# A change to a kernel

A Trainium2 kernel in Tile for eight cores. Each change is traced through the code before it is run; then its result is given, and at the end why.

## The inputs

From the reference program:

~~~python
D_MODEL = 1024
BATCH = 1
SEQ = 256
DEPTH = 1
N_MIXERS = 2
ATTN_HEADS = 8
HEAD_DIM = D_MODEL // ATTN_HEADS
MOBA_BLOCK = 256
MOBA_TOPK = 3
Q_CHUNK = 16
CONV_WIDTH = 3
FFN_HIDDEN = ((-(-8 * D_MODEL // 3) + 255) // 256) * 256
RMS_EPS = 1e-6
N_ATTN_LAYERS = (DEPTH + N_MIXERS - 1) // N_MIXERS
N_CONV_LAYERS = DEPTH // N_MIXERS
kernel_name = "moba_shortconv_hybrid_trunk"
_drawn_inputs = setup_float32
def setup_float32(seed: int = 0) -> dict:
    key = jax.random.key(0)
    ks = jax.random.split(key, 12)
    D, F = D_MODEL, FFN_HIDDEN
    na, nc = N_ATTN_LAYERS, N_CONV_LAYERS
    f32 = jnp.float32
    def w(k, shape, fan_in):
        return jax.random.normal(k, shape, f32) * (fan_in ** -0.5)
    def gain(k, shape):
        return 1.0 + 0.05 * jax.random.normal(k, shape, f32)
    return {
        "x": jax.random.normal(ks[0], (BATCH, SEQ, D), f32),
        "attn_norm": gain(ks[1], (na, D)),
        "attn_w_qkv": w(ks[2], (na, D, 3 * ATTN_HEADS * HEAD_DIM), D),
        "attn_w_o": w(ks[3], (na, ATTN_HEADS * HEAD_DIM, D), ATTN_HEADS * HEAD_DIM),
        "conv_norm": gain(ks[4], (nc, D)),
        "conv_w_in": w(ks[5], (nc, D, 3 * D), D),
        "conv_w": w(ks[6], (nc, CONV_WIDTH, D), CONV_WIDTH),
        "conv_w_out": w(ks[7], (nc, D, D), D),
        "ffn_norm": gain(ks[8], (DEPTH, D)),
        "ffn_w_in": w(ks[9], (DEPTH, D, 2 * F), D),
        "ffn_w_out": w(ks[10], (DEPTH, F, D), F),
        "final_norm": gain(ks[11], (D,)),
    }
def setup_float32(seed=0):
    import zlib
    import numpy as np
    out = dict(_drawn_inputs(seed))
    spreads = {}
    factors = {'attn_norm': 2.971, 'ffn_norm': 3.823}
    for name, (base, spread) in spreads.items():
        noise = np.random.default_rng([zlib.crc32(name.encode()), seed]).standard_normal(out[name].shape)
        drawn = base * np.exp(spread * noise) if base else spread * noise
        out[name] = __import__('jax').numpy.asarray(drawn.astype(out[name].dtype))
    for name, factor in factors.items():
        out[name] = (out[name] * factor).astype(out[name].dtype)
    return out
def setup_inputs():
    return {k: jnp.asarray(v).astype(jnp.bfloat16) for k, v in setup_float32(0).items()}
~~~

## The kernel

This version passes the check below.

~~~python
import concourse.bass as bass
import concourse.tile as tile
from concourse import mybir
BF = mybir.dt.bfloat16
F32 = mybir.dt.float32
I32 = mybir.dt.int32
AF = mybir.ActivationFunctionType
OP = mybir.AluOpType
AX = mybir.AxisListType
D = 1024
S = 256
NT = 2
FC = 352
EPS = 1e-6
SCALE = 128 ** -0.5
NEG = -1e30
MESH = ("core_a", "core_b", "hbm")
def input_shard_spec():
    return {
        "attn_w_o": (None, None, MESH),
        "ffn_w_out": (None, None, MESH),
        "final_norm": (MESH,),
    }
def kernel(tc, ins, outs):
    nc = tc.nc
    x = ins["x"]
    out = outs[0]
    pid = nc.sync.partition_id()
    with (
        tc.sbuf_pool(name="w", bufs=1) as wp,
        tc.sbuf_pool(name="act", bufs=1) as ap,
        tc.sbuf_pool(name="tmp", bufs=2) as tp,
        tc.psum_pool(name="ps", bufs=6) as pp,
        tc.psum_pool(name="pt", bufs=2) as pt,
    ):
        xs = [wp.tile([128, D], BF, name=f"x{h}") for h in range(NT)]
        for h in range(NT):
            (nc.sync if h == 0 else nc.scalar).dma_start(out=xs[h][:], in_=x[0, h * 128:(h + 1) * 128, :])
        ga = wp.tile([128, 8], BF, name="ga")
        gf = wp.tile([128, 8], BF, name="gf")
        with nc.allow_non_contiguous_dma(reason="norm gains"):
            nc.scalar.dma_start(out=ga[:], in_=ins["attn_norm"][0, :].rearrange("(k p) -> p k", p=128))
            nc.scalar.dma_start(out=gf[:], in_=ins["ffn_norm"][0, :].rearrange("(k p) -> p k", p=128))
        gfin = wp.tile([128, 128], BF, name="gfin")
        nc.scalar.dma_start(out=gfin[:], in_=ins["final_norm"][:].unsqueeze(0).to_broadcast([128, 128]))
        wq = wp.tile([128, 3, 8, 128], BF, name="wq")
        wqv = ins["attn_w_qkv"][0, :, :].rearrange("(k p) c -> p k c", p=128)
        for t in range(3):
            nc.sync.dma_start(out=wq[:, t, :, :], in_=wqv[:, :, bass.ds(pid * 128 + t * D, 128)])
        xo = wp.tile([128, NT, 128], BF, name="xo")
        nc.sync.dma_start(out=xo[:], in_=x[0, :, bass.ds(pid * 128, 128)].rearrange("(h p) c -> p h c", p=128))
        wo = wp.tile([128, 8, 128], BF, name="wo")
        nc.sync.dma_start(out=wo[:], in_=ins["attn_w_o"][0, :, :].rearrange("(k p) c -> p k c", p=128))
        wi = wp.tile([128, 8, 2, FC], BF, name="wi")
        wiv = ins["ffn_w_in"][0, :, :].rearrange("(k p) c -> p k c", p=128)
        for t in range(2):
            nc.sync.dma_start(out=wi[:, :, t, :], in_=wiv[:, :, bass.ds(pid * FC + t * 2816, FC)])
        wx = wp.tile([128, 3, 8, 128], BF, name="wx")
        wxv = ins["ffn_w_out"][0, :, :].rearrange("(r f) c -> f r c", r=8)
        for j in range(3):
            n = min(128, FC - j * 128)
            nc.sync.dma_start(out=wx[:n, j, :, :], in_=wxv[j * 128:j * 128 + n, :, :])
        ident = wp.tile([128, 128], BF, name="ident")
        nc.gpsimd.memset(ident[:], 1.0)
        nc.gpsimd.affine_select(out=ident[:], in_=ident[:], pattern=[[-1, 128]], compare_op=OP.is_equal, fill=0.0,
                                base=0, channel_multiplier=1)
        mask = wp.tile([128, 128], BF, name="mask")
        nc.gpsimd.memset(mask[:], 0.0)
        nc.gpsimd.affine_select(out=mask[:], in_=mask[:], pattern=[[-1, 128]], compare_op=OP.is_ge, fill=NEG,
                                base=0, channel_multiplier=1)
        ones = wp.tile([128, 1], BF, name="ones")
        nc.vector.memset(ones[:], 1.0)
        nhalf = wp.tile([128, 1], F32, name="nhalf")
        nc.vector.memset(nhalf[:], -0.5)
        warm = wp.tile([128, 1], F32, name="warm")
        nc.scalar.activation(warm[:], nhalf[:], AF.Exp)
        gff = wp.tile([128, 8], F32, name="gff")
        nc.vector.tensor_copy(gff[:], gf[:])
        def rstd_of(dst, ss):
            v = tp.tile([128, 1], F32, name="var")
            nc.gpsimd.tensor_scalar(v[:], ss, 1.0 / D, EPS, OP.mult, OP.add)
            nc.gpsimd.tensor_tensor(dst, v[:], nhalf[:], OP.pow)
        xT = wp.tile([128, 8, S], BF, name="xT")
        for h in range(NT):
            junk = tp.tile([128, D], BF, name="junk")
            ss = tp.tile([128, 1], F32, name="ss")
            if h == 0:
                nc.scalar.activation(junk[:], xs[h][:], AF.Square, accum_out=ss[:])
            else:
                nc.vector.tensor_tensor_reduce(junk[:], xs[h][:], xs[h][:], 1.0, 0.0, OP.mult, OP.add, ss[:])
            r = tp.tile([128, 1], F32, name="r")
            rstd_of(r[:], ss[:])
            xn = tp.tile([128, D], BF, name="xn")
            nc.vector.tensor_scalar(xn[:], xs[h][:], r[:], None, OP.mult)
            tps = pt.tile([128, 8, 128], BF, name="tps")
            for k in range(8):
                nc.tensor.transpose(tps[:, k, :], xn[:, k * 128:(k + 1) * 128], ident[:])
            nc.vector.tensor_tensor(xT[:, :, h * 128:(h + 1) * 128], tps[:], ga[:].unsqueeze(2).to_broadcast([128, 8, 128]),
                                    OP.mult)
        xoT = wp.tile([128, NT, 128], BF, name="xoT")
        tps = pt.tile([128, 8, 128], BF, name="tps")
        for h in range(NT):
            nc.tensor.transpose(tps[:, h, :], xo[:, h, :], ident[:])
        nc.scalar.copy(xoT[:], tps[:, 0:2, :])
        q = wp.tile([128, S], BF, name="q")
        kk = wp.tile([128, S], BF, name="kk")
        v = wp.tile([128, NT, 128], BF, name="v")
        for t, dst in ((0, q), (1, kk)):
            acc = pp.tile([128, 512], F32, name="acc")
            for k in range(8):
                nc.tensor.matmul(acc[:, 0:S], wq[:, t, k, :], xT[:, k, :], start=k == 0, stop=k == 7)
            if t == 0:
                nc.scalar.copy(dst[:], acc[:, 0:S])
            else:
                nc.vector.tensor_copy(dst[:], acc[:, 0:S])
        for h in range(NT):
            acc = pp.tile([128, 512], F32, name="acc")
            for k in range(8):
                nc.tensor.matmul(acc[:, 0:128], xT[:, k, h * 128:(h + 1) * 128], wq[:, 2, k, :], start=k == 0, stop=k == 7)
            nc.scalar.copy(v[:, h, :], acc[:, 0:128])
        atA = [wp.tile([128, 8, 128], BF, name=f"atA{h}") for h in range(NT)]
        x1A = [wp.tile([128, 8, 128], BF, name=f"x1A{h}") for h in range(NT)]
        stA = [wp.tile([128, 8, 1], F32, name=f"stA{h}") for h in range(NT)]
        acA = [wp.tile([128, 8, 384], BF, name=f"acA{h}") for h in range(NT)]
        fiA = [wp.tile([128, 8, 65], I32, name=f"fiA{h}") for h in range(NT)]
        shared = [t[:] for t in (*atA, *x1A, *stA, *acA, *fiA)]
        with tc.collective(replica_groups=[list(range(8))], shared_outs=shared, sems=10) as cc:
            sems = list(cc.sems)
            def bcast(dst, src):
                sem = sems.pop()
                inc = cc.remote_dma_broadcast_einops(dst, src, remote_sem=sem, repeat="R p f -> S p R f")
                cc.wait_inc(sem, inc, acquire=[dst])
            for h in range(NT):
                nk = (h + 1) * 128
                sps = pp.tile([128, 512], F32, name="acc")
                if h:
                    nc.tensor.matmul(sps[:, 0:128], q[:, 128:256], kk[:, 0:128], start=True, stop=True)
                nc.tensor.matmul(sps[:, nk - 128:nk], ident[:], mask[:], start=True, stop=False)
                nc.tensor.matmul(sps[:, nk - 128:nk], q[:, h * 128:(h + 1) * 128], kk[:, nk - 128:nk], start=False, stop=True)
                mx = tp.tile([128, 1], F32, name="mx")
                nc.vector.reduce_max(mx[:], sps[:, 0:nk], axis=AX.X)
                nc.vector.tensor_scalar(mx[:], mx[:], -SCALE, None, OP.mult)
                p = tp.tile([128, 256], BF, name="p")
                sm = tp.tile([128, 1], F32, name="sm")
                nc.scalar.activation(p[:, 0:nk], sps[:, 0:nk], AF.Exp, bias=mx[:], scale=SCALE, accum_out=sm[:])
                nc.vector.reciprocal(sm[:], sm[:])
                nc.vector.tensor_scalar(p[:, 0:nk], p[:, 0:nk], sm[:], None, OP.mult)
                tps = pt.tile([128, 8, 128], BF, name="tps")
                for j in range(h + 1):
                    nc.tensor.transpose(tps[:, j, :], p[:, j * 128:(j + 1) * 128], ident[:])
                pT = tp.tile([128, 2, 128], BF, name="pT")
                nc.vector.tensor_copy(pT[:, 0:h + 1, :], tps[:, 0:h + 1, :])
                acc = pp.tile([128, 512], F32, name="acc")
                for j in range(h + 1):
                    nc.tensor.matmul(acc[:, 0:128], v[:, j, :], pT[:, j, :], start=j == 0, stop=j == h)
                at = tp.tile([128, 128], BF, name="at")
                nc.vector.tensor_copy(at[:], acc[:, 0:128])
                bcast(atA[h][:], at[:])
            for k in range(8):
                nc.vector.tensor_scalar(wi[:, k, :, :], wi[:, k, :, :], gff[:, k:k + 1], None, OP.mult)
            x1b = [None] * NT
            for h in range(NT):
                acc = pp.tile([128, 512], F32, name="acc")
                for k in range(8):
                    nc.tensor.matmul(acc[:, 0:128], wo[:, k, :], atA[h][:, k, :], start=k == 0, stop=k == 7)
                b = tp.tile([128, 128], BF, name="x1b")
                x1b[h] = b
                nc.vector.tensor_tensor(b[:], acc[:, 0:128], xoT[:, h, :], OP.add)
                bcast(x1A[h][:], b[:])
                sq = tp.tile([128, 128], BF, name="sq")
                nc.scalar.activation(sq[:], b[:], AF.Square)
                sacc = pp.tile([128, 512], F32, name="acc")
                nc.tensor.matmul(sacc[:, 0:1], sq[:], ones[:], start=True, stop=True)
                st = tp.tile([128, 1], F32, name="st")
                nc.vector.tensor_copy(st[:], sacc[:, 0:1])
                bcast(stA[h][:], st[:])
            for h in range(NT):
                g = pp.tile([128, 512], F32, name="acc")
                u = pp.tile([128, 512], F32, name="acc")
                for k in range(8):
                    nc.tensor.matmul(g[:, 0:FC], x1A[h][:, k, :], wi[:, k, 0, :], start=k == 0, stop=k == 7)
                    nc.tensor.matmul(u[:, 0:FC], x1A[h][:, k, :], wi[:, k, 1, :], start=k == 0, stop=k == 7)
                ss = tp.tile([128, 1], F32, name="ss2")
                nc.vector.reduce_sum(ss[:], stA[h][:, :, 0], axis=AX.X)
                r = tp.tile([128, 1], F32, name="r2")
                rstd_of(r[:], ss[:])
                hr = tp.tile([128, 1], F32, name="hr")
                nc.vector.tensor_scalar(hr[:], r[:], 0.5, None, OP.mult)
                hr2 = tp.tile([128, 1], F32, name="hr2")
                nc.vector.tensor_tensor(hr2[:], hr[:], r[:], OP.mult)
                t = tp.tile([128, FC], F32, name="t")
                nc.scalar.activation(t[:], g[:, 0:FC], AF.Tanh, scale=hr[:])
                a = tp.tile([128, FC], F32, name="a")
                nc.vector.scalar_tensor_tensor(a[:], t[:], 1.0, g[:, 0:FC], OP.add, OP.mult)
                b = tp.tile([128, 384], BF, name="b")
                nc.vector.scalar_tensor_tensor(b[:, 0:FC], a[:], hr2[:], u[:, 0:FC], OP.mult, OP.mult)
                nc.vector.memset(b[:, FC:384], 0.0)
                tps = pt.tile([128, 8, 128], BF, name="tps")
                for j in range(3):
                    nc.tensor.transpose(tps[:, j, :], b[:, j * 128:(j + 1) * 128], ident[:])
                bT = tp.tile([128, 384], BF, name="bT")
                nc.vector.tensor_copy(bT[:], tps[:, 0:3, :].rearrange("p j t -> p (j t)"))
                bcast(acA[h][:], bT[:])
            for h in range(NT):
                acc = pp.tile([128, 512], F32, name="acc")
                nc.tensor.matmul(acc[:, 0:128], x1b[h][:], ident[:], start=True, stop=False)
                for j in range(3):
                    n = min(128, FC - j * 128)
                    for r in range(8):
                        nc.tensor.matmul(acc[:, 0:128], acA[h][:n, r, j * 128:(j + 1) * 128], wx[:n, j, r, :],
                                         start=False, stop=j == 2 and r == 7)
                fi = tp.tile([128, 65], I32, name="fi")
                junk2 = tp.tile([128, 128], BF, name="junk2")
                nc.scalar.activation(junk2[:], acc[:, 0:128], AF.Square, accum_out=fi[:, 64:65].bitcast(F32))
                nc.vector.tensor_tensor(fi[:, 0:64].bitcast(BF), acc[:, 0:128], gfin[:], OP.mult)
                bcast(fiA[h][:], fi[:])
            for h in range(NT):
                ss = tp.tile([128, 1], F32, name="ss3")
                nc.vector.reduce_sum(ss[:], fiA[h][:, :, 64:65].bitcast(F32).rearrange("p r o -> p (r o)"), axis=AX.X)
                r = tp.tile([128, 1], F32, name="r3")
                rstd_of(r[:], ss[:])
                o = tp.tile([128, 8, 128], BF, name="o")
                nc.vector.tensor_scalar(o[:], fiA[h][:, :, 0:64].bitcast(BF), r[:], None, OP.mult)
                nc.sync.dma_start(out=out[0, h * 128:(h + 1) * 128, :], in_=o[:].rearrange("p r c -> p (r c)"))
~~~

## The check

Each version is built for the chip and then run in the instruction-level simulator with its race detector on. The run must end, and the outputs must be finite and agree with the reference within bounds. A version can fail by a data race, a semaphore race, a deadlock, NaN or inf, wrong values, a read of memory that it has not written, or a refusal by the build. The simulator fills memory that was never written with NaN and refuses most reads of bytes that still belong to an earlier tile. Tile gives a tile its slot at its first write; tiles of one tag take their slots in the order in which the code first writes them, while other ready work may be reordered; a deadlock over slots is found when the kernel is built.

## Change 1, to the kernel above

~~~diff
--- before.py
+++ after.py
@@ -7,10 +7,12 @@
 AF = mybir.ActivationFunctionType
 OP = mybir.AluOpType
 AX = mybir.AxisListType
+ET = mybir.EngineType
 D = 1024
 S = 256
 NT = 2
 FC = 352
+FJ = ((0, 128), (128, 128), (256, 96))
 EPS = 1e-6
 SCALE = 128 ** -0.5
 NEG = -1e30
@@ -19,6 +21,7 @@
     return {
         "attn_w_o": (None, None, MESH),
         "ffn_w_out": (None, None, MESH),
+        "ffn_norm": (None, MESH),
         "final_norm": (MESH,),
     }
 def kernel(tc, ins, outs):
@@ -26,27 +29,34 @@
     x = ins["x"]
     out = outs[0]
     pid = nc.sync.partition_id()
+    def after(inst, other):
+        tc.add_manual_dep(inst.ins, other.ins.name,
+                          mybir.DependencyInfo(mybir.DependencyClass.Sync, mybir.DependencyReason.DATA), reason="pace")
     with (
         tc.sbuf_pool(name="w", bufs=1) as wp,
-        tc.sbuf_pool(name="act", bufs=1) as ap,
         tc.sbuf_pool(name="tmp", bufs=2) as tp,
-        tc.psum_pool(name="ps", bufs=6) as pp,
+        tc.psum_pool(name="ps", bufs=5) as pp,
         tc.psum_pool(name="pt", bufs=2) as pt,
+        tc.psum_pool(name="pw", bufs=1) as pw,
+        tc.manual_schedule(engines={ET.PE, ET.DVE, ET.Activation, ET.Pool, ET.SP}),
     ):
+        def acc_tile():
+            return pp.tile([128, 512], F32, name="acc")
+        def tps_tile():
+            return pt.tile([128, 8, 128], BF, name="tps")
         xs = [wp.tile([128, D], BF, name=f"x{h}") for h in range(NT)]
-        for h in range(NT):
-            (nc.sync if h == 0 else nc.scalar).dma_start(out=xs[h][:], in_=x[0, h * 128:(h + 1) * 128, :])
-        ga = wp.tile([128, 8], BF, name="ga")
-        gf = wp.tile([128, 8], BF, name="gf")
-        with nc.allow_non_contiguous_dma(reason="norm gains"):
-            nc.scalar.dma_start(out=ga[:], in_=ins["attn_norm"][0, :].rearrange("(k p) -> p k", p=128))
-            nc.scalar.dma_start(out=gf[:], in_=ins["ffn_norm"][0, :].rearrange("(k p) -> p k", p=128))
-        gfin = wp.tile([128, 128], BF, name="gfin")
-        nc.scalar.dma_start(out=gfin[:], in_=ins["final_norm"][:].unsqueeze(0).to_broadcast([128, 128]))
+        gn = wp.tile([8, 128], BF, name="gn")
+        gn2 = wp.tile([1, 128], BF, name="gn2")
+        nc.sync.dma_start(out=xs[0][:], in_=x[0, 0:128, :])
+        nc.sync.dma_start(out=gn[:], in_=ins["attn_norm"][0, :].rearrange("(k p) -> k p", p=128))
+        nc.sync.dma_start(out=xs[1][:], in_=x[0, 128:256, :])
         wq = wp.tile([128, 3, 8, 128], BF, name="wq")
         wqv = ins["attn_w_qkv"][0, :, :].rearrange("(k p) c -> p k c", p=128)
-        for t in range(3):
-            nc.sync.dma_start(out=wq[:, t, :, :], in_=wqv[:, :, bass.ds(pid * 128 + t * D, 128)])
+        for c in range(2):
+            for t in range(3):
+                nc.sync.dma_start(out=wq[:, t, c * 4:c * 4 + 4, :],
+                                  in_=wqv[:, c * 4:c * 4 + 4, bass.ds(pid * 128 + t * D, 128)])
+        nc.sync.dma_start(out=gn2[:], in_=ins["ffn_norm"][0:1, :])
         xo = wp.tile([128, NT, 128], BF, name="xo")
         nc.sync.dma_start(out=xo[:], in_=x[0, :, bass.ds(pid * 128, 128)].rearrange("(h p) c -> p h c", p=128))
         wo = wp.tile([128, 8, 128], BF, name="wo")
@@ -55,11 +65,24 @@
         wiv = ins["ffn_w_in"][0, :, :].rearrange("(k p) c -> p k c", p=128)
         for t in range(2):
             nc.sync.dma_start(out=wi[:, :, t, :], in_=wiv[:, :, bass.ds(pid * FC + t * 2816, FC)])
+        gfin = wp.tile([128, 128], BF, name="gfin")
+        nc.sync.dma_start(out=gfin[:], in_=ins["final_norm"][:].unsqueeze(0).to_broadcast([128, 128]))
         wx = wp.tile([128, 3, 8, 128], BF, name="wx")
         wxv = ins["ffn_w_out"][0, :, :].rearrange("(r f) c -> f r c", r=8)
-        for j in range(3):
-            n = min(128, FC - j * 128)
-            nc.sync.dma_start(out=wx[:n, j, :, :], in_=wxv[j * 128:j * 128 + n, :, :])
+        def load_wx(j, q, dep):
+            f0, n = FJ[j]
+            d = nc.sync.dma_start(out=wx[:n, j, q * 4:q * 4 + 4, :], in_=wxv[f0:f0 + n, q * 4:q * 4 + 4, :])
+            after(d, dep)
+        zer = wp.tile([128, 512], BF, name="zer")
+        nc.vector.memset(zer[:], 0.0)
+        ones = wp.tile([128, 1], BF, name="ones")
+        nc.vector.memset(ones[:], 1.0)
+        nhalf = wp.tile([128, 2], F32, name="nhalf")
+        nc.vector.memset(nhalf[:], -0.5)
+        epst = wp.tile([128, 1], F32, name="epst")
+        nc.vector.memset(epst[:], EPS)
+        warm = wp.tile([128, 1], F32, name="warm")
+        nc.scalar.activation(warm[:], epst[:], AF.Exp)
         ident = wp.tile([128, 128], BF, name="ident")
         nc.gpsimd.memset(ident[:], 1.0)
         nc.gpsimd.affine_select(out=ident[:], in_=ident[:], pattern=[[-1, 128]], compare_op=OP.is_equal, fill=0.0,
@@ -68,157 +91,195 @@
         nc.gpsimd.memset(mask[:], 0.0)
         nc.gpsimd.affine_select(out=mask[:], in_=mask[:], pattern=[[-1, 128]], compare_op=OP.is_ge, fill=NEG,
                                 base=0, channel_multiplier=1)
-        ones = wp.tile([128, 1], BF, name="ones")
-        nc.vector.memset(ones[:], 1.0)
-        nhalf = wp.tile([128, 1], F32, name="nhalf")
-        nc.vector.memset(nhalf[:], -0.5)
-        warm = wp.tile([128, 1], F32, name="warm")
-        nc.scalar.activation(warm[:], nhalf[:], AF.Exp)
-        gff = wp.tile([128, 8], F32, name="gff")
-        nc.vector.tensor_copy(gff[:], gf[:])
-        def rstd_of(dst, ss):
-            v = tp.tile([128, 1], F32, name="var")
-            nc.gpsimd.tensor_scalar(v[:], ss, 1.0 / D, EPS, OP.mult, OP.add)
-            nc.gpsimd.tensor_tensor(dst, v[:], nhalf[:], OP.pow)
+        identf = wp.tile([128, 128], F32, name="identf")
+        nc.gpsimd.tensor_copy(identf[:], ident[:])
+        wps = pw.tile([128, 512], F32, name="wps")
+        def spin(n, cols=512):
+            for _ in range(n):
+                nc.tensor.matmul(wps[:, 0:cols], zer[:, 0:128], zer[:, 0:cols], start=True, stop=True)
+        spin(8)
+        g9 = wp.tile([128, 9], F32, name="g9")
+        ss = wp.tile([128, 2], F32, name="ss")
         xT = wp.tile([128, 8, S], BF, name="xT")
+        tx = [None, None]
         for h in range(NT):
+            tx[h] = tps_tile()
+            for k in range(8):
+                nc.tensor.transpose(tx[h][:, k, :], xs[h][:, k * 128:(k + 1) * 128], ident[:])
+            if h == 0:
+                gps = pw.tile([128, 16], BF, name="gps", tag="wps")
+                nc.tensor.transpose(gps[:, 0:8], gn[:], ident[0:8, 0:8])
+                nc.vector.tensor_copy(g9[:, 0:8], gps[:, 0:8])
             junk = tp.tile([128, D], BF, name="junk")
-            ss = tp.tile([128, 1], F32, name="ss")
-            if h == 0:
-                nc.scalar.activation(junk[:], xs[h][:], AF.Square, accum_out=ss[:])
-            else:
-                nc.vector.tensor_tensor_reduce(junk[:], xs[h][:], xs[h][:], 1.0, 0.0, OP.mult, OP.add, ss[:])
-            r = tp.tile([128, 1], F32, name="r")
-            rstd_of(r[:], ss[:])
-            xn = tp.tile([128, D], BF, name="xn")
-            nc.vector.tensor_scalar(xn[:], xs[h][:], r[:], None, OP.mult)
-            tps = pt.tile([128, 8, 128], BF, name="tps")
-            for k in range(8):
-                nc.tensor.transpose(tps[:, k, :], xn[:, k * 128:(k + 1) * 128], ident[:])
-            nc.vector.tensor_tensor(xT[:, :, h * 128:(h + 1) * 128], tps[:], ga[:].unsqueeze(2).to_broadcast([128, 8, 128]),
-                                    OP.mult)
-        xoT = wp.tile([128, NT, 128], BF, name="xoT")
-        tps = pt.tile([128, 8, 128], BF, name="tps")
+            nc.scalar.activation(junk[:], xs[h][:], AF.Square, accum_out=ss[:, h:h + 1])
+            n = 8 if h == 0 else 6
+            nc.vector.tensor_tensor(xT[:, 0:n, h * 128:(h + 1) * 128], tx[h][:, 0:n, :],
+                                    g9[:, 0:n].unsqueeze(2).to_broadcast([128, n, 128]), OP.mult)
+            for k in range(n, 8):
+                nc.scalar.activation(xT[:, k, h * 128:(h + 1) * 128], tx[h][:, k, :], AF.Copy, scale=g9[:, k:k + 1])
+        r = wp.tile([128, 2], F32, name="r")
+        var = wp.tile([128, 2], F32, name="var")
+        nc.gpsimd.tensor_scalar(var[:], ss[:], 1.0 / D, EPS, OP.mult, OP.add)
+        nc.gpsimd.tensor_tensor(r[:], var[:], nhalf[:], OP.pow)
+        sr = wp.tile([128, 2], F32, name="sr")
+        nc.gpsimd.tensor_scalar(sr[:], r[:], SCALE, None, OP.mult)
+        nsr = wp.tile([128, 2], F32, name="nsr")
+        nc.gpsimd.tensor_scalar(nsr[:], r[:], -SCALE, None, OP.mult)
+        qa, ka = acc_tile(), acc_tile()
+        va = [acc_tile(), acc_tile()]
+        rb = wp.tile([128, S], F32, name="rb")
+        for c in range(2):
+            for t, dst in ((0, qa), (1, ka)):
+                for k in range(c * 4, c * 4 + 4):
+                    nc.tensor.matmul(dst[:, 0:S], wq[:, t, k, :], xT[:, k, :], start=k == 0, stop=k == 7)
+            for h in range(NT):
+                for k in range(c * 4, c * 4 + 4):
+                    nc.tensor.matmul(va[h][:, 0:128], xT[:, k, h * 128:(h + 1) * 128], wq[:, 2, k, :], start=k == 0, stop=k == 7)
+            if c == 0:
+                rps = acc_tile()
+                for h in range(NT):
+                    nc.tensor.matmul(rps[:, h * 128:(h + 1) * 128], r[:, h:h + 1].to_broadcast([128, 128]), identf[:],
+                                     start=True, stop=True)
+                nc.scalar.copy(rb[:], rps[:, 0:S])
+        q = wp.tile([128, S], F32, name="q")
+        kk = wp.tile([128, S], F32, name="kk")
+        v = wp.tile([128, NT, 128], BF, name="v")
+        nc.scalar.copy(q[:], qa[:, 0:S])
+        nc.vector.tensor_tensor(kk[:], ka[:, 0:S], rb[:], OP.mult)
         for h in range(NT):
-            nc.tensor.transpose(tps[:, h, :], xo[:, h, :], ident[:])
-        nc.scalar.copy(xoT[:], tps[:, 0:2, :])
-        q = wp.tile([128, S], BF, name="q")
-        kk = wp.tile([128, S], BF, name="kk")
-        v = wp.tile([128, NT, 128], BF, name="v")
-        for t, dst in ((0, q), (1, kk)):
-            acc = pp.tile([128, 512], F32, name="acc")
-            for k in range(8):
-                nc.tensor.matmul(acc[:, 0:S], wq[:, t, k, :], xT[:, k, :], start=k == 0, stop=k == 7)
-            if t == 0:
-                nc.scalar.copy(dst[:], acc[:, 0:S])
-            else:
-                nc.vector.tensor_copy(dst[:], acc[:, 0:S])
-        for h in range(NT):
-            acc = pp.tile([128, 512], F32, name="acc")
-            for k in range(8):
-                nc.tensor.matmul(acc[:, 0:128], xT[:, k, h * 128:(h + 1) * 128], wq[:, 2, k, :], start=k == 0, stop=k == 7)
-            nc.scalar.copy(v[:, h, :], acc[:, 0:128])
+            nc.scalar.activation(v[:, h, :], va[h][:, 0:128], AF.Copy, scale=r[:, h:h + 1])
         atA = [wp.tile([128, 8, 128], BF, name=f"atA{h}") for h in range(NT)]
         x1A = [wp.tile([128, 8, 128], BF, name=f"x1A{h}") for h in range(NT)]
         stA = [wp.tile([128, 8, 1], F32, name=f"stA{h}") for h in range(NT)]
-        acA = [wp.tile([128, 8, 384], BF, name=f"acA{h}") for h in range(NT)]
+        acA = [[wp.tile([n, 8, 128], BF, name=f"acA{h}{j}") for j, (_, n) in enumerate(FJ)] for h in range(NT)]
         fiA = [wp.tile([128, 8, 65], I32, name=f"fiA{h}") for h in range(NT)]
-        shared = [t[:] for t in (*atA, *x1A, *stA, *acA, *fiA)]
-        with tc.collective(replica_groups=[list(range(8))], shared_outs=shared, sems=10) as cc:
+        shared = [t[:] for t in (*atA, *x1A, *stA, *acA[0], *acA[1], *fiA)]
+        with tc.collective(replica_groups=[list(range(8))], shared_outs=shared, sems=14) as cc:
             sems = list(cc.sems)
             def bcast(dst, src):
                 sem = sems.pop()
                 inc = cc.remote_dma_broadcast_einops(dst, src, remote_sem=sem, repeat="R p f -> S p R f")
                 cc.wait_inc(sem, inc, acquire=[dst])
+                return cc.last_trigger
+            sps = [acc_tile(), acc_tile()]
+            p = [wp.tile([128, (h + 1) * 128], BF, name=f"p{h}") for h in range(NT)]
+            sm = [wp.tile([128, 1], F32, name=f"sm{h}") for h in range(NT)]
             for h in range(NT):
                 nk = (h + 1) * 128
-                sps = pp.tile([128, 512], F32, name="acc")
                 if h:
-                    nc.tensor.matmul(sps[:, 0:128], q[:, 128:256], kk[:, 0:128], start=True, stop=True)
-                nc.tensor.matmul(sps[:, nk - 128:nk], ident[:], mask[:], start=True, stop=False)
-                nc.tensor.matmul(sps[:, nk - 128:nk], q[:, h * 128:(h + 1) * 128], kk[:, nk - 128:nk], start=False, stop=True)
+                    nc.tensor.matmul(sps[h][:, 0:128], q[:, 128:256], kk[:, 0:128], start=True, stop=True)
+                nc.tensor.matmul(sps[h][:, nk - 128:nk], ident[:], mask[:], start=True, stop=False)
+                nc.tensor.matmul(sps[h][:, nk - 128:nk], q[:, h * 128:(h + 1) * 128], kk[:, nk - 128:nk], start=False, stop=True)
+            for h in range(NT):
+                nk = (h + 1) * 128
                 mx = tp.tile([128, 1], F32, name="mx")
-                nc.vector.reduce_max(mx[:], sps[:, 0:nk], axis=AX.X)
-                nc.vector.tensor_scalar(mx[:], mx[:], -SCALE, None, OP.mult)
-                p = tp.tile([128, 256], BF, name="p")
-                sm = tp.tile([128, 1], F32, name="sm")
-                nc.scalar.activation(p[:, 0:nk], sps[:, 0:nk], AF.Exp, bias=mx[:], scale=SCALE, accum_out=sm[:])
-                nc.vector.reciprocal(sm[:], sm[:])
-                nc.vector.tensor_scalar(p[:, 0:nk], p[:, 0:nk], sm[:], None, OP.mult)
-                tps = pt.tile([128, 8, 128], BF, name="tps")
+                nc.vector.reduce_max(mx[:], sps[h][:, 0:nk], axis=AX.X)
+                nmx = tp.tile([128, 1], F32, name="nmx")
+                nc.vector.tensor_tensor(nmx[:], mx[:], nsr[:, h:h + 1], OP.mult)
+                nc.scalar.activation(p[h][:], sps[h][:, 0:nk], AF.Exp, bias=nmx[:], scale=sr[:, h:h + 1], accum_out=sm[h][:])
+            at = [wp.tile([128, 128], BF, name=f"at{h}") for h in range(NT)]
+            trig = []
+            for h in range(NT):
+                nc.vector.reciprocal(sm[h][:], sm[h][:])
+                nc.vector.tensor_scalar(p[h][:], p[h][:], sm[h][:], None, OP.mult)
+            for h in range(NT):
+                tps = tps_tile()
                 for j in range(h + 1):
-                    nc.tensor.transpose(tps[:, j, :], p[:, j * 128:(j + 1) * 128], ident[:])
+                    nc.tensor.transpose(tps[:, j, :], p[h][:, j * 128:(j + 1) * 128], ident[:])
                 pT = tp.tile([128, 2, 128], BF, name="pT")
-                nc.vector.tensor_copy(pT[:, 0:h + 1, :], tps[:, 0:h + 1, :])
-                acc = pp.tile([128, 512], F32, name="acc")
+                (nc.vector.tensor_copy if h else nc.scalar.copy)(pT[:, 0:h + 1, :], tps[:, 0:h + 1, :])
+                acc = acc_tile()
                 for j in range(h + 1):
                     nc.tensor.matmul(acc[:, 0:128], v[:, j, :], pT[:, j, :], start=j == 0, stop=j == h)
-                at = tp.tile([128, 128], BF, name="at")
-                nc.vector.tensor_copy(at[:], acc[:, 0:128])
-                bcast(atA[h][:], at[:])
-            for k in range(8):
-                nc.vector.tensor_scalar(wi[:, k, :, :], wi[:, k, :, :], gff[:, k:k + 1], None, OP.mult)
+                (nc.vector.tensor_copy if h else nc.scalar.copy)(at[h][:], acc[:, 0:128])
+                trig.append(bcast(atA[h][:], at[h][:]))
+            for j in range(2):
+                load_wx(0, j, trig[1])
+            xoT = wp.tile([128, NT, 128], BF, name="xoT")
+            xoG = wp.tile([128, NT, 128], F32, name="xoG")
+            tps = tps_tile()
+            nc.tensor.transpose(tps[:, 2, 0:1], gn2[:], ident[0:1, 0:1])
+            for h in range(NT):
+                nc.tensor.transpose(tps[:, h, :], xo[:, h, :], ident[:])
+            nc.vector.tensor_copy(g9[:, 8:9], tps[:, 2, 0:1])
+            nc.vector.tensor_copy(xoT[:], tps[:, 0:2, :])
+            nc.vector.tensor_scalar(xoG[:], xoT[:], g9[:, 8:9], None, OP.mult)
+            spin(4)
             x1b = [None] * NT
             for h in range(NT):
-                acc = pp.tile([128, 512], F32, name="acc")
+                acc = acc_tile()
                 for k in range(8):
                     nc.tensor.matmul(acc[:, 0:128], wo[:, k, :], atA[h][:, k, :], start=k == 0, stop=k == 7)
-                b = tp.tile([128, 128], BF, name="x1b")
+                xg = wp.tile([128, 128], BF, name=f"xg{h}")
+                nc.vector.scalar_tensor_tensor(xg[:], acc[:, 0:128], g9[:, 8:9], xoG[:, h, :], OP.mult, OP.add)
+                tr = bcast(x1A[h][:], xg[:])
+                b = wp.tile([128, 128], BF, name=f"x1b{h}")
                 x1b[h] = b
                 nc.vector.tensor_tensor(b[:], acc[:, 0:128], xoT[:, h, :], OP.add)
-                bcast(x1A[h][:], b[:])
                 sq = tp.tile([128, 128], BF, name="sq")
                 nc.scalar.activation(sq[:], b[:], AF.Square)
-                sacc = pp.tile([128, 512], F32, name="acc")
+                sacc = acc_tile()
                 nc.tensor.matmul(sacc[:, 0:1], sq[:], ones[:], start=True, stop=True)
-                st = tp.tile([128, 1], F32, name="st")
-                nc.vector.tensor_copy(st[:], sacc[:, 0:1])
+                st = wp.tile([128, 1], F32, name=f"st{h}")
+                nc.scalar.copy(st[:], sacc[:, 0:1])
                 bcast(stA[h][:], st[:])
-            for h in range(NT):
-                g = pp.tile([128, 512], F32, name="acc")
-                u = pp.tile([128, 512], F32, name="acc")
-                for k in range(8):
-                    nc.tensor.matmul(g[:, 0:FC], x1A[h][:, k, :], wi[:, k, 0, :], start=k == 0, stop=k == 7)
-                    nc.tensor.matmul(u[:, 0:FC], x1A[h][:, k, :], wi[:, k, 1, :], start=k == 0, stop=k == 7)
-                ss = tp.tile([128, 1], F32, name="ss2")
-                nc.vector.reduce_sum(ss[:], stA[h][:, :, 0], axis=AX.X)
-                r = tp.tile([128, 1], F32, name="r2")
-                rstd_of(r[:], ss[:])
-                hr = tp.tile([128, 1], F32, name="hr")
-                nc.vector.tensor_scalar(hr[:], r[:], 0.5, None, OP.mult)
-                hr2 = tp.tile([128, 1], F32, name="hr2")
-                nc.vector.tensor_tensor(hr2[:], hr[:], r[:], OP.mult)
-                t = tp.tile([128, FC], F32, name="t")
-                nc.scalar.activation(t[:], g[:, 0:FC], AF.Tanh, scale=hr[:])
-                a = tp.tile([128, FC], F32, name="a")
-                nc.vector.scalar_tensor_tensor(a[:], t[:], 1.0, g[:, 0:FC], OP.add, OP.mult)
-                b = tp.tile([128, 384], BF, name="b")
-                nc.vector.scalar_tensor_tensor(b[:, 0:FC], a[:], hr2[:], u[:, 0:FC], OP.mult, OP.mult)
-                nc.vector.memset(b[:, FC:384], 0.0)
-                tps = pt.tile([128, 8, 128], BF, name="tps")
-                for j in range(3):
-                    nc.tensor.transpose(tps[:, j, :], b[:, j * 128:(j + 1) * 128], ident[:])
-                bT = tp.tile([128, 384], BF, name="bT")
-                nc.vector.tensor_copy(bT[:], tps[:, 0:3, :].rearrange("p j t -> p (j t)"))
-                bcast(acA[h][:], bT[:])
-            for h in range(NT):
-                acc = pp.tile([128, 512], F32, name="acc")
+            for j in range(1, 3):
+                for qq in range(2):
+                    load_wx(j, qq, tr)
+            spin(4)
+            hr = wp.tile([128, 2], F32, name="hr")
+            hr2 = wp.tile([128, 2], F32, name="hr2")
+            for h in range(NT):
+                s2 = tp.tile([128, 1], F32, name="s2")
+                nc.vector.reduce_sum(s2[:], stA[h][:, :, 0], axis=AX.X)
+                v2 = tp.tile([128, 1], F32, name="v2")
+                nc.gpsimd.tensor_scalar(v2[:], s2[:], 1.0 / D, EPS, OP.mult, OP.add)
+                r2 = tp.tile([128, 1], F32, name="r2")
+                nc.gpsimd.tensor_tensor(r2[:], v2[:], nhalf[:, 0:1], OP.pow)
+                nc.vector.tensor_scalar(hr[:, h:h + 1], r2[:], 0.5, None, OP.mult)
+                nc.vector.tensor_tensor(hr2[:, h:h + 1], hr[:, h:h + 1], r2[:], OP.mult)
+                pend = None
+                for j, (f0, n) in enumerate(FJ):
+                    gu = acc_tile()
+                    guv = gu[:, 0:2 * n].rearrange("p (t n) -> p t n", t=2)
+                    for k in range(8):
+                        nc.tensor.matmul(guv, x1A[h][:, k, :], wi[:, k, :, f0:f0 + n], start=k == 0, stop=k == 7)
+                    t = tp.tile([128, 128], F32, name="t")
+                    nc.scalar.activation(t[:, 0:n], gu[:, 0:n], AF.Tanh, scale=hr[:, h:h + 1])
+                    a = tp.tile([128, 128], F32, name="a")
+                    nc.vector.scalar_tensor_tensor(a[:, 0:n], t[:, 0:n], 1.0, gu[:, 0:n], OP.add, OP.mult)
+                    b = tp.tile([128, 128], BF, name="b")
+                    nc.vector.scalar_tensor_tensor(b[:, 0:n], a[:, 0:n], hr2[:, h:h + 1], gu[:, n:2 * n], OP.mult, OP.mult)
+                    def finish(h=h, j=j, n=n, b=b):
+                        tps = tps_tile()
+                        nc.tensor.transpose(tps[:n, 0, :], b[:, 0:n], ident[:])
+                        bT = wp.tile([n, 128], BF, name=f"bT{h}{j}")
+                        nc.scalar.copy(bT[:], tps[:n, 0, :])
+                        bcast(acA[h][j][:], bT[:])
+                    if pend:
+                        pend()
+                    pend = finish
+                pend()
+            nc.scalar.activation(warm[:], epst[:], AF.Sqrt)
+            for h in range(NT):
+                acc = acc_tile()
                 nc.tensor.matmul(acc[:, 0:128], x1b[h][:], ident[:], start=True, stop=False)
-                for j in range(3):
-                    n = min(128, FC - j * 128)
-                    for r in range(8):
-                        nc.tensor.matmul(acc[:, 0:128], acA[h][:n, r, j * 128:(j + 1) * 128], wx[:n, j, r, :],
-                                         start=False, stop=j == 2 and r == 7)
-                fi = tp.tile([128, 65], I32, name="fi")
+                for j, (f0, n) in enumerate(FJ):
+                    for rr in range(8):
+                        nc.tensor.matmul(acc[:, 0:128], acA[h][j][:, rr, :], wx[:n, j, rr, :],
+                                         start=False, stop=j == 2 and rr == 7)
+                fi = wp.tile([128, 65], I32, name=f"fi{h}")
                 junk2 = tp.tile([128, 128], BF, name="junk2")
                 nc.scalar.activation(junk2[:], acc[:, 0:128], AF.Square, accum_out=fi[:, 64:65].bitcast(F32))
                 nc.vector.tensor_tensor(fi[:, 0:64].bitcast(BF), acc[:, 0:128], gfin[:], OP.mult)
                 bcast(fiA[h][:], fi[:])
             for h in range(NT):
-                ss = tp.tile([128, 1], F32, name="ss3")
-                nc.vector.reduce_sum(ss[:], fiA[h][:, :, 64:65].bitcast(F32).rearrange("p r o -> p (r o)"), axis=AX.X)
-                r = tp.tile([128, 1], F32, name="r3")
-                rstd_of(r[:], ss[:])
+                s3 = tp.tile([128, 1], F32, name="s3")
+                nc.vector.reduce_sum(s3[:], fiA[h][:, :, 64:65].bitcast(F32).rearrange("p r o -> p (r o)"), axis=AX.X)
+                sd = tp.tile([128, 1], F32, name="sd")
+                nc.scalar.activation(sd[:], s3[:], AF.Sqrt, bias=epst[:], scale=1.0 / D)
+                r3 = tp.tile([128, 1], F32, name="r3")
+                nc.vector.reciprocal(r3[:], sd[:])
                 o = tp.tile([128, 8, 128], BF, name="o")
-                nc.vector.tensor_scalar(o[:], fiA[h][:, :, 0:64].bitcast(BF), r[:], None, OP.mult)
+                nc.vector.tensor_scalar(o[:], fiA[h][:, :, 0:64].bitcast(BF), r3[:], None, OP.mult)
                 nc.sync.dma_start(out=out[0, h * 128:(h + 1) * 128, :], in_=o[:].rearrange("p r c -> p (r c)"))
~~~

### Trace

1. The hunks in order.
 - Constants: `ET`, `FJ`; the `ffn_norm` shard becomes one `[1, 128]` slice per core.
 - Pools: `act` goes; `ps` falls from 6 to 5; `pw` with `bufs=1` is new; `tc.manual_schedule` covers PE, DVE, Activation, Pool, SP.
 - Loads: all on `nc.sync`; `gn [8,128]`, `gn2 [1,128]`; `wq` in six pieces; `wx` in six pieces tied by `after` to broadcast triggers.
 - Setup: `zer`, `epst`, `nhalf [128,2]`, `identf`, and `wps` in `pw` with `spin`.
 - Norm: raw x is transposed, gains come from `g9`; `gps` in `pw` with `tag="wps"`; `r`, `sr`, `nsr` are applied later.
 - QKV: `qa, ka, va[0], va[1], rps` from `acc`; `q`, `kk` become F32.
 - Collective: `sems=14`, `acA` split per j.
 - Attention, FFN and tail: reordered; `spin(4)` twice; a Sqrt/reciprocal for the last norm.

2. PSUM space. `acc` is 512 x 4 = 2048 bytes, one bank, 5 slots. `tps` is 8 x 128 x 2 = 2048 bytes, one bank, 2 slots. `pw` holds one tag with one slot, if `gps` really shares it. 5 + 2 + 1 = 8 banks, the whole PSUM. It fits only because `gps` and `wps` share a bank.

3. Do the two tiles of `pw` have disjoint lifetimes? `wps = pw.tile([128, 512], F32, name="wps")` has the default tag `wps`; `gps = pw.tile([128, 16], BF, name="gps", tag="wps")` asks for the same one. With `bufs=1` the tag has a single slot.
 - `spin(8)` makes eight matmuls into `wps[:, 0:512]`; the first gives `wps` the slot.
 - In the norm loop at h = 0, PE makes eight transposes of `xs[0]`, then `nc.tensor.transpose(gps[:, 0:8], gn[:], ident[0:8, 0:8])`, the first write of `gps`. It needs the slot back.
 - `spin` is a closure over the same `wps` object. No new `pw.tile` call is inside it. After the attention broadcasts, `spin(4)` writes `wps` four more times; after the x1 loop another `spin(4)` does so again.
 A tile's release depends on all its accessors, so `wps` is released after 8 + 4 + 4 = 16 matmuls, not after the first 8.

4. Can the last eight of those matmuls run before the `gps` transpose? Their operands are only `zer`, so data alone would let them. But `tc.manual_schedule(engines={ET.PE, ...})` names PE, and the transpose precedes both later spins in PE's written order. PE is then to pass a transpose that waits for the release of `wps`, while that release waits for matmuls behind it on PE. This is a cycle on one engine.
 The transposed gains feed `g9[:, 0:8]`, then `xT`; nothing in the printed lines moves the spins forward. The body of `manual_schedule` is not printed; its name and its engine list are what the reading of written order rests on.

5. Could the second tile instead simply take the bytes? Then later spins would write into a released tile, which would also be a fault, though of another kind. The rule that a release depends on all accessors settles it for the cycle.

6. Other `acc` slots. `qa, ka, va[0], va[1]` are first written in the c = 0 pass, then `rps`: five slots, all taken. `sps[0]` needs a release: `qa` is freed by `nc.scalar.copy(q[:], ...)`, and `sps[1]` takes the slot `ka` leaves after the `kk` product. Neither waits on PE work behind it. Later `acc` tiles reuse in order, each with its readers before the next need. No cycle here.

7. `tps` slots: `tx[0]`, `tx[1]` fill both. The two attention tiles follow once DVE and Activation have read the first two. In the FFN, `finish` takes one slot for each j, and is read at once by `nc.scalar.copy(bT[:], ...)`. Closed.

8. Accumulation bits. The q, k and v groups interleave by c, but each stands in its own bank, so the `start` of one clears nothing of another; the PSUM page of the Trainium skill makes the zero region one bank by quadrants. `rps` has two `start=True` matmuls in one bank on disjoint columns, each complete in itself, so clearing bits loses no data.

9. Arithmetic. `rps[m, n]` is the sum over k of `r[k] * identf[k, n]`, which is `r[n]`: the key scale along columns, used in `kk`. Queries get `sr` through the Exp scale and `nsr` in the bias; `v` gets `r` by token row. `xg` is (acc + xo) times the gain, while `x1b` and the squares stay ungained. These agree with the old formulas.

10. Semaphores and shapes. Broadcasts: 2 for `atA`, 2 for `x1A`, 2 for `stA`, 6 for `acA`, 2 for `fiA` = 14, as `sems=14`. `guv` for n = 128 is 256 fp32 columns, for n = 96 it is 192; both are inside a bank. The last `acA` and `bT` have 96 partitions, equal to `wx[:n, 2]`. Pool's new operands (`var`, `r`, `sr`, `nsr`, `identf`) all lie in SBUF.

11. `load_wx` puts SP loads behind triggers of `trig[1]` and `tr`. `wq`, `wo`, `wi`, `gfin` are queued earlier, so the triggers do not wait on those loads. No second cycle shows.

12. Weighing. The cycle of step 4 lies on every schedule: `gps` needs the only slot of tag `wps`, still owned by a tile whose last writes stand behind it on PE. It is met when the kernel is built, before any value is computed. A space refusal would come first only if the tags were distinct, and the code gives them the same one. The forecast is a slot deadlock.

Verdict before the run: it deadlocks (chance of passing: 6 in 100).

### Result

The version deadlocked.

~~~text
concourse.bass_interp.DeadlockException: Deadlock detected!
Tile gps_179 (needed by I-180, InstMatmult from kernel.py::111) is waiting for a slot of tag 'wps' of pool 'pw' (bufs=1); all of that tag's slots are held by wps_158.
If the tiles on a line above must be live at the same time, raise bufs= for their tag or give some of them another tag.
Core 0, ins I-181, InstTensorCopy from kernel.py::112 deadlocked waiting for instruction I-180, InstMatmult from kernel.py::111 to complete in instruction I-181
Core 0, ins I-184, InstTensorTensor from kernel.py::116 deadlocked waiting for instruction I-181, InstTensorCopy from kernel.py::112 to complete in instruction I-184
Core 0, ins I-186, InstMatmult from kernel.py::108 deadlocked waiting for instruction I-180, InstMatmult from kernel.py::111 to start in instruction I-186
Core 0, ins I-187, InstMatmult from kernel.py::108 deadlocked waiting for instruction I-186, InstMatmult from kernel.py::108 to start in instruction I-187
Core 0, ins I-188, InstMatmult from kernel.py::108 deadlocked waiting for instruction I-186, InstMatmult from kernel.py::108 to start in instruction I-188
Core 0, ins I-190, InstMatmult from kernel.py::108 deadlocked waiting for instruction I-189, InstMatmult from concourse/k
~~~

## Trying a fix

Steps 3 and 4 found it: `gps_179`, first written by I-180, waits for the only slot of tag 'wps', held by `wps_158`, which the later `spin(4)` calls still write. A repair can end that lifetime before `gps`; one tile per `spin` call does so within the eight banks.

~~~diff
--- before.py
+++ after.py
@@ -94,6 +94,6 @@
         identf = wp.tile([128, 128], F32, name="identf")
         nc.gpsimd.tensor_copy(identf[:], ident[:])
-        wps = pw.tile([128, 512], F32, name="wps")
         def spin(n, cols=512):
+            wps = pw.tile([128, 512], F32, name="wps")
             for _ in range(n):
                 nc.tensor.matmul(wps[:, 0:cols], zer[:, 0:128], zer[:, 0:cols], start=True, stop=True)
~~~

The slot now passes from the `spin(8)` tile to `gps`, then to the two `spin(4)` tiles, each released by work already ahead on PE or by the DVE copy into `g9`. PSUM stays at 5 + 2 + 1 banks. The `acc` and `tps` orders show no second cycle. What remains is a fault hidden behind this one: the manual dependencies of `load_wx`, the fp32 score matmuls or a race in the split broadcasts. A pass is likelier. Chance of passing: 83 in 100.

The patched version passed the check.

The run confirms that one tile for each `spin` call removes the slot wait and that nothing hidden behind it fails the check; the patched version was not run on a chip. The patch cures the fault. All 16 spin matmuls and the shared bank stay, and no part of the change is given up. `gps` still waits for the tile of `spin(8)`, but those matmuls precede it on PE anyway. The one run does not test the change's other hunks alone.

## Why change 1 failed

The deciding rules are slot sharing by tag and release only after all accessors; both come from how Tile allocates. The wait becomes a cycle because PE keeps its written order, in which the later spins stand behind the `gps` transpose. That the later spins withhold the release follows from the code, where only `spin` touches `wps`. Before the change no pool `pw` existed: each PSUM tile came from `ps` or `pt`, was allocated just before its first write and was not written again after its last read.

On a chip. The build stops while the instructions are being ordered, so no program exists and nothing reaches a chip.

The trace in hindsight. The forecast was right. Steps 3 and 4 decided it. Recounting gives 16 spin matmuls, 8 banks and 14 broadcasts, as the trace has them.

Step 6 is loose: "`sps[1]` takes the slot `ka` leaves" passes over `rps`, whose only reader, the `rb` copy, is written before the copy to `q`. The readers of all five tiles, `rps`, `qa`, `ka` and the two of `va`, are written before the first `sps` matmul; which slot goes to which tile is not printed, and no cycle follows.

Step 11 is false where it says that the triggers do not wait on the earlier loads. `trig[1]` does depend on the `wq` loads, through `v` and `at[1]`, and `tr` also on `wo`; what excludes a cycle there is that these loads are written before the `wx` loads on SP and neither trigger needs `wx`. The patched version keeps these lines and passed.

Step 4 rested on the name `manual_schedule`, whose body is not printed; I-186 waiting for I-180 "to start" bears out that PE kept the written order there.

To carry over. When a change gives a new tile the tag of a `bufs=1` tile, look for every later read or write of the first tile, including those inside a helper closure called further down. One such access that must come after the new tile's first write, by the written order that `manual_schedule` keeps on an engine or through data, makes the slot wait a cycle.
